# A change to a kernel

A Trainium2 kernel in raw Bass. Each change is traced through the code before it is run; then its result is given, and at the end why.

## The inputs

From the reference program:

~~~python
D_MODEL = 1024
BATCH = 1
SEQ = 256
DEPTH = 1
MEM_LEN = 256
NSA_HEAD_DIM = 64
NSA_WIDTH = D_MODEL // 2
NSA_HEADS = NSA_WIDTH // NSA_HEAD_DIM
NSA_KV_GROUPS = 2
NSA_Q_PER_KV = NSA_HEADS // NSA_KV_GROUPS
CMP_BLOCK = 32
CMP_STRIDE = 16
CMP_HIDDEN = 2 * NSA_HEAD_DIM
SLC_BLOCK = 64
SLC_TOPN = 16
SLC_QBLOCK = 64
WIN = 512
WIN_QBLOCK = 128
FORCE_SCORE = 1e4
HG_DK = 128
HG_DV = HG_DK
HG_HEADS = (D_MODEL - NSA_WIDTH) // HG_DK
HG_CHUNK = 64
XA_HEADS = 4
XA_HEAD_DIM = D_MODEL // XA_HEADS
PEER_HEADS = 8
PEER_NKEYS = 128
PEER_N_EXPERTS = PEER_NKEYS * PEER_NKEYS
PEER_DKEY = 128
PEER_TOPK = 16
PEER_TOKEN_BLOCK = 128
IN_SPLITS = (NSA_WIDTH,) + (NSA_KV_GROUPS * NSA_HEAD_DIM,) * 6 + (NSA_HEADS * 3,) + (HG_HEADS * HG_DK, HG_HEADS * HG_DK, HG_HEADS * HG_DV, HG_HEADS * HG_DV)
IN_COLS = sum(IN_SPLITS)
LN_EPS = 1e-5
NEG_INF = -1e30
DEEPNORM_ALPHA = (2.0 * DEPTH) ** 0.25
DEEPNORM_BETA = (8.0 * DEPTH) ** -0.25
_drawn_inputs = setup_inputs
def setup_inputs(seed: int = 0) -> dict:
    key = jax.random.key(seed)
    ks = jax.random.split(key, 18)
    def nrm(k, shape, scale):
        return jax.random.normal(k, shape, jnp.float32) * scale
    D = D_MODEL
    return {
        'x': nrm(ks[0], (BATCH, SEQ, D), 1.0),
        'mem': nrm(ks[1], (BATCH, MEM_LEN, D), 1.0),
        'w_in': nrm(ks[2], (DEPTH, D, IN_COLS), D ** -0.5),
        'cmp_pos': nrm(ks[3], (DEPTH, 2, CMP_BLOCK, NSA_HEAD_DIM), 0.1),
        'cmp_w1': nrm(ks[4], (DEPTH, 2, CMP_BLOCK * NSA_HEAD_DIM, CMP_HIDDEN), (CMP_BLOCK * NSA_HEAD_DIM) ** -0.5),
        'cmp_w2': nrm(ks[5], (DEPTH, 2, CMP_HIDDEN, NSA_HEAD_DIM), CMP_HIDDEN ** -0.5),
        'hgrn_lb_logits': nrm(ks[6], (DEPTH + 1, HG_HEADS, HG_DK), 0.5),
        'hgrn_norm_w': 1.0 + nrm(ks[7], (DEPTH, HG_HEADS, HG_DV), 0.02),
        'w_out': nrm(ks[8], (DEPTH, D, D), D ** -0.5 * DEEPNORM_BETA),
        'xa_wq': nrm(ks[9], (DEPTH, D, D), D ** -0.5),
        'xa_wkv': nrm(ks[10], (DEPTH, D, 2 * D), D ** -0.5),
        'xa_wo': nrm(ks[11], (DEPTH, D, D), D ** -0.5 * DEEPNORM_BETA),
        'peer_wq': nrm(ks[12], (DEPTH, D, PEER_HEADS * PEER_DKEY), D ** -0.5),
        'peer_subkeys': nrm(ks[13], (DEPTH, PEER_HEADS, 2, PEER_NKEYS, PEER_DKEY // 2), (PEER_DKEY // 2) ** -0.5),
        'peer_down': nrm(ks[14], (DEPTH, PEER_N_EXPERTS, D), D ** -0.5),
        'peer_up': nrm(ks[15], (DEPTH, PEER_N_EXPERTS, D), DEEPNORM_BETA),
        'ln_g': 1.0 + nrm(ks[16], (DEPTH, 3, D), 0.02),
        'ln_b': nrm(ks[17], (DEPTH, 3, D), 0.02),
    }
def setup_inputs(seed=0):
    import zlib
    import numpy as np
    out = dict(_drawn_inputs(seed))
    spreads = {}
    factors = {'hgrn_norm_w': 3.239}
    for name, (base, spread) in spreads.items():
        noise = np.random.default_rng([zlib.crc32(name.encode()), seed]).standard_normal(out[name].shape)
        drawn = base * np.exp(spread * noise) if base else spread * noise
        out[name] = jnp.asarray(drawn.astype(out[name].dtype))
    for name, factor in factors.items():
        out[name] = (out[name] * factor).astype(out[name].dtype)
    return out
~~~

## The kernel

This version passes the check below. Parts that the changes do not touch are left out, as marked.

~~~python
import numpy as np
import concourse.bass as bass
import concourse.mybir as mybir
FP32 = mybir.dt.float32
F32R = mybir.dt.float32r
BF16 = mybir.dt.bfloat16
U32 = mybir.dt.uint32
U16 = mybir.dt.uint16
ACT = mybir.ActivationFunctionType
ALU = mybir.AluOpType
AX = mybir.AxisListType
P = 128
D = 1024
S = 256
NT = S // P
KD = D // P
HD = 64
NH = 8
G = 2
REP = NH // G
CB, CS = 32, 16
NC = (S - CB) // CS + 1
HH = 4
XH = 4
PH = 8
TOPK = 16
NK = 128
E_TILES = NK * NK // P
ALPHA = 2.0 ** 0.25
EPS = 1e-5
VG = 2 * P + 3 * NH
RUNS = [("kc", "T", 1), ("vc", "T", 1), ("ks", "T", 1), ("kw", "T", 1), ("q", "T", 4), ("vg", "R", 1),
        ("hq", "T", HH), ("hf", "T", HH), ("hv", "R", 1), ("hg", "R", 1),
        ("mk", "T", KD), ("mv", "R", 2), ("wo", "R", 2), ("xq", "T", KD), ("xo", "R", 2), ("pq", "T", KD)]
def plan():
    tiles, at, use = [], {}, 0
    for name, kind, count in RUNS:
        at[name] = len(tiles)
        for i in range(count):
            if kind == "T":
                tiles.append((name, kind, i, 0, KD, P, True, True, use))
                use += 1
            else:
                cols = VG if name == "vg" else 512
                per = D // cols
                k = 0
                while k < KD:
                    m = min(per, KD - k)
                    tiles.append((name, kind, i, k, m, cols, k == 0, k + m == KD, use))
                    k += m
                use += NT
    return tiles, at, use
TILES, AT, USES = plan()
N1 = len(TILES)
DEPTH = 4
EARLY = 8
HALF = E_TILES // 2
VECTOR_READS = ("wo", "xo")
def consumers():
    count, out = [0, 0], []
    for name, kind, i, k0, m, cols, first, last, use in TILES:
        if first:
            v = int(name in VECTOR_READS)
            for _ in range(1 if kind == "T" else NT):
                count[v] += 1
                out.append((v, count[v]))
    return out, count
TAKEN, TAKEN_ALL = consumers()
UNITS = [(b, g, t) for b in range(2) for g in range(G) for t in range(NT)]
# ... lines 70 to 72 left out
    def gemm(k):
        nonlocal n
        for _ in range(k):
            out.append(("gemm", n))
            n += 1
# ... lines 78 to 112 left out
ORDER = order()
class Steps:
    def __init__(self, engine, semaphore):
        self.engine, self.semaphore, self.count = engine, semaphore, 0
    def __call__(self, instruction):
        instruction.then_inc(self.semaphore, 1)
        self.count += 1
    def wait(self):
        self.engine.wait_ge(self.semaphore, self.count)
def build(nc, a):
    from contextlib import ExitStack
    ctx = ExitStack()
    with ctx:
        base = -(-nc.sbuf_base // 32) * 32
        place = {"at": base}
        def sb(name, shape, dt=FP32, at=None):
            size = int(np.prod(shape[1:])) * {FP32: 4, F32R: 4, BF16: 2, U32: 4}[dt]
            size = -(-size // 32) * 32
            where = place["at"] if at is None else at
            if at is None:
                place["at"] += size
            return nc.alloc_sbuf_tensor_at(name, shape, dt, offset=where)
        def ps(name, shape, dt=FP32):
            return ctx.enter_context(nc.psum_tensor(name, shape, dt))
        def sem(name):
            return ctx.enter_context(nc.semaphore(name))
        ident = sb("ident", [P, P])
        identb = sb("identb", [P, P], BF16)
        iota = sb("iota", [P, P])
# ... lines 142 to 147 left out
        def raw_slot(i):
            at = place["at"]
            raw.append(sb(f"raw{i}", [P, D]))
            lo.append(sb(f"lo{i}", [P, D], F32R, at=at))
# ... lines 152 to 154 left out
        H = sb("H", [P, E_TILES, S])
# ... lines 156 to 160 left out
        chosen_s = sb("chosen_s", [P, PH * NT, TOPK])
        i1T = sb("i1T", [P, S])
        i2T = sb("i2T", [P, S])
        gT = sb("gT", [P, S])
        route_at = place["at"]
        unit_s = sb("unit_s", [P, 2, NK])
        unit_w = sb("unit_w", [P, 2, NK])
        unit_c = sb("unit_c", [P, 2, TOPK, TOPK])
        unit_m = sb("unit_m", [P, 2, TOPK])
        unit_i = sb("unit_i", [P, 2, TOPK], U32)
        unit_if = sb("unit_if", [P, 2, TOPK])
        unit_t = sb("unit_t", [P, TOPK])
        unit_p = sb("unit_p", [P, TOPK], U32)
        unit_ab = sb("unit_ab", [P, 2, TOPK], U32)
        unit_abf = sb("unit_abf", [P, 2, TOPK])
        iota16 = sb("iota16", [P, TOPK])
        gate_z = sb("gate_z", [P, PH * NT], at=route_at)
        hold_v = sb("hold_v", [P, 8])
        one2 = [sb(f"one2_{i}", [P, 4, NK]) for i in range(2)]
        one1 = [sb(f"one1_{i}", [P, 4, HALF]) for i in range(2)]
        assert place["at"] <= nc.sbuf_usable_end, place["at"] - nc.sbuf_usable_end
        ln_last = sb("ln_last", [P, 2, D], at=B_at)
        a_hi = [sb(f"act_hi{i}", [P, S], F32R, at=B_at + 8192 + 1024 * i) for i in range(4)]
        a_lo = [sb(f"act_lo{i}", [P, S], F32R, at=B_at + 12288 + 1024 * i) for i in range(4)]
        place["at"] = R_at
        for i in range(DEPTH, EARLY):
            raw_slot(i)
        o_hi = sb("o_hi", [P, KD, S], F32R)
        o_lo = sb("o_lo", [P, KD, S], F32R)
        ln_gb = sb("ln_gb", [P, 2, D])
        xk_at = place["at"]
        xk = sb("xk", [P, KD, S])
# ... lines 193 to 235 left out
        QF = sb("QF", [P, HH, S])
        KB = sb("KB", [P, HH, S])
# ... lines 238 to 264 left out
        hi_done, lo_done, tile_used = sem("hi_done"), sem("lo_done"), sem("tile_used")
# ... lines 266 to 269 left out
        split_hi, split_lo = sem("split_hi"), sem("split_lo")
        act_took, dve_took = sem("act_took"), sem("dve_took")
        took = (act_took, dve_took)
        blocks_ready, hidden_done, hidden_out, tanh_done, gelu_ready = (
            sem("blocks_ready"), sem("hidden_done"), sem("hidden_out"), sem("tanh_done"), sem("gelu_ready"))
        cmp_done, cmp_out = sem("cmp_done"), sem("cmp_out")
        s_done, max_done, exp_done, turned, probsT_ready, pv_done, combined = (
            sem("s_done"), sem("max_done"), sem("exp_done"), sem("turned"), sem("probsT_ready"),
            sem("pv_done"), sem("combined"))
        lb_exp, lb_max = sem("lb_exp"), sem("lb_max")
        att_zero, decay_ready, level_done, level_merged, factors_ready = (
            sem("att_zero"), sem("decay_ready"), sem("level_done"), sem("level_merged"), sem("factors_ready"))
        off_ready, read_done, read_out_ready, var_ready, std_ready, rec_ready = (
            sem("off_ready"), sem("read_done"), sem("read_out_ready"), sem("var_ready"), sem("std_ready"),
            sem("rec_ready"))
        turn_done, turn_hi, turn_lo = sem("turn_done"), sem("turn_hi"), sem("turn_lo")
        norm_ready = sem("norm_ready")
        score_done, score_out = sem("score_done"), sem("score_out")
        h_out, routed = sem("h_out"), sem("routed")
        shifted, gate_exp, gate_ready, index_done, index_out = (
            sem("shifted"), sem("gate_exp"), sem("gate_ready"), sem("index_done"), sem("index_out"))
        one_ready, gates_done, gated = sem("one_ready"), sem("gates_done"), sem("gated")
        act_hi, act_lo = sem("act_hi"), sem("act_lo")
        dve_step = sem("dve_step")
        block = ctx.enter_context(nc.Block())
        XU = len(UNITS) + NT
        def unit(u):
            if u < len(UNITS):
                b, g, t = UNITS[u]
                return b, g, t, REP, P * (t + 1)
            if u < XU:
                return 2, 0, u - len(UNITS), NH, NC
            return 3, 0, u - XU, XH, S
        @block.sync
        def _(sp):
            sp.dma_start(xT[:], a["xT"]).then_inc(x_in, 16)
            for n in range(N1):
                if n >= EARLY:
                    sp.wait_ge(tile_used, n - EARLY + 1)
                sp.dma_start(raw[n % EARLY][:], a["w_stream"][n]).then_inc(raw_in[n % EARLY], 16)
                if n == 3:
                    sp.dma_start(memT[:], a["memT"]).then_inc(mem_in, 16)
            def table(name, j, i, used):
                sp.wait_ge(tile_used, used)
                sp.dma_start(raw[(N1 + i) % DEPTH][:], a[name][j]).then_inc(table_in[i], 16)
            with sp.Fori(0, E_TILES // DEPTH) as it:
                for i in range(DEPTH):
# ... lines 317 to 325 left out
        def _(pool):
# ... lines 327 to 331 left out
            pool.dma_start(lb[:, 0:2, :], a["lb"]).then_inc(rec_in, 16)
            pool.dma_start(norm_w[:], a["norm_w"].broadcast_to([P, 512])).then_inc(rec_in, 16)
            for i, name in enumerate(("ln_g", "ln_b")):
                pool.dma_start(ln_gb[:, i, :], a[name][0:1, :].broadcast_to([P, D])).then_inc(ln_in, 16)
            pool.memset(att[:], 0.0).then_inc(att_zero, 1)
            pool.wait_ge(act_took, 2)
# ... lines 338 to 345 left out
            for i, name in enumerate(("ln_g", "ln_b")):
                pool.dma_start(ln_gb[:, i, :], a[name][1:2, :].broadcast_to([P, D])).then_inc(ln_in, 16)
            pool.dma_start(subk[:], a["subk"]).then_inc(subk_in, 16)
            pool.dma_start(iota16[:], a["iota16"]).then_inc(subk_in, 16)
            pool.wait_ge(h_out, E_TILES)
            for i, name in enumerate(("ln_g", "ln_b")):
                pool.dma_start(ln_last[:, i, :], a[name][2:3, :].broadcast_to([P, D])).then_inc(ln_in, 16)
        @block.scalar
        def _(act):
            def split(n):
                act.wait_ge(raw_in[n % EARLY], 16 * (n // EARLY + 1))
                if n >= DEPTH:
                    act.wait_ge(tile_used, n - DEPTH + 1)
                act.activation(hi[n % DEPTH][:], raw[n % EARLY][:], ACT.Copy).then_inc(hi_done, 1)
            def split_table(n, i, arrived):
                s = (N1 + i) % DEPTH
                act.wait_ge(table_in[i % DEPTH], arrived)
                act.wait_ge(tile_used, n - DEPTH + 1)
                act.activation(hi[s][:], raw[s][:], ACT.Copy).then_inc(hi_done, 1)
            def take(n):
                name, kind, i, k0, m, cols, first, last, use = TILES[n]
                if not last or name in VECTOR_READS:
                    return
                act.wait_ge(tile_used, n + 1)
                if kind == "T":
                    src = psG[use % 2][:, 0:S]
                    if name == "hf":
                        act.activation(Fa[:, i * S:(i + 1) * S], src, ACT.Tanh, scale=0.5).then_inc(act_took, 1)
                        return
                    if name == "pq" and i == 0:
                        act.wait_ge(turned, XU + NT)
                    dst = {"kc": kvc[:, 0, :], "vc": kvc[:, 1, :], "ks": kT[0][:], "kw": kT[1][:],
                           "q": qT[:, i % REP, :], "hq": hq[:, i % HH, :], "mk": xk[:, i, :], "xq": xq[:, i, :],
                           "pq": qryT[:, i, :]}[name]
                    act.activation(dst, src, ACT.Copy).then_inc(act_took, 1)
                    return
                for t in range(NT):
                    src = psG[(use + t) % 2]
                    if name == "vg":
                        act.activation(vg[:, t, 0:2 * P], src[:, 0:2 * P], ACT.Copy)
                        act.activation(vg[:, t, 2 * P:VG], src[:, 2 * P:VG], ACT.Tanh, scale=0.5).then_inc(act_took, 1)
                    elif name == "hv":
                        act.activation(hv[:, t, :], src[:], ACT.Copy).then_inc(act_took, 1)
                    elif name == "hg":
                        act.activation(hg[:, t, :], src[:], ACT.Copy)
                        act.activation(hg_t[:, t, :], src[:], ACT.Tanh, scale=0.5).then_inc(act_took, 1)
                    else:
                        act.activation(xv[:, t, i * 512:(i + 1) * 512], src[:], ACT.Copy).then_inc(act_took, 1)
            def exp_unit(u):
                b, g, t, heads, keys = unit(u)
# ... lines 396 to 403 left out
                for r in range(heads):
                    last = act.activation(probs[:, r * S:r * S + keys], psS[:, r * S:r * S + keys], ACT.Exp,
                                          bias=neg_max[:, u % 2, r:r + 1], scale=scale,
                                          accum_out=row_sum[:, u % 2, r:r + 1])
                last.then_inc(exp_done, 1)
            def take_probsT(u):
                b, g, t, heads, keys = unit(u)
                act.wait_ge(turned, u + 1)
                if u:
                    act.wait_ge(pv_done, u)
                if b == 2:
                    act.activation(probsT[0:NC, 0:NH * P], psT[0:NC, 0:NH * P], ACT.Copy).then_inc(probsT_ready, 1)
                else:
                    w = heads * P * (keys // P)
                    act.activation(probsT[:, 0:w], psT[:, 0:w], ACT.Copy).then_inc(probsT_ready, 1)
            act.wait_ge(x_in, 16)
            act.activation(o_hi[:], xT[:], ACT.Copy).then_inc(split_hi, 1)
            for n in range(DEPTH):
                split(n)
            act.wait_ge(lb_max, 1)
            act.activation(lb[:, 2:4, :], lb[:, 2:4, :], ACT.Exp).then_inc(lb_exp, 1)
            for what, i in ORDER:
                if what == "gemm":
                    if i + DEPTH < N1:
                        split(i + DEPTH)
                    else:
                        split_table(i + DEPTH, i + DEPTH - N1, 16 * ((i + DEPTH - N1) // DEPTH + 1))
                    take(i)
                    if i == AT["hq"]:
                        act.wait_ge(mem_in, 16)
                        act.activation(b_hi[:], memT[:], ACT.Copy).then_inc(split_hi, 1)
                elif what == "gelu":
                    act.wait_ge(hidden_done, 1)
                    act.activation(hx[:], psM[:, 0:2 * G * NC], ACT.Copy).then_inc(hidden_out, 1)
                    act.wait_ge(hidden_out, 2)
                    act.activation(hy[:], hy[:], ACT.Tanh, scale=(2 / np.pi) ** 0.5).then_inc(tanh_done, 1)
                elif what == "compressed":
                    act.wait_ge(cmp_done, 1)
                    act.activation(kcmp[:], psM[:, 128:128 + NC], ACT.Copy)
                    act.activation(vcmp[:], psM[0:NC, 256:256 + P], ACT.Copy).then_inc(cmp_out, 1)
                elif what == "scores":
                    exp_unit(i)
                elif what == "turn_probs":
                    take_probsT(i)
                elif what == "level" and i == 8:
                    act.wait_ge(level_done, 9)
                    act.activation(att_off[:], psS[:, 0:HH * P], ACT.Copy).then_inc(off_ready, 1)
                elif what == "read_out":
                    act.wait_ge(read_done, i + 1)
                    act.activation(oh[:, i, :], psO[:, i * 512:(i + 1) * 512], ACT.Copy).then_inc(read_out_ready, 1)
                elif what == "rms":
                    act.wait_ge(var_ready, 1)
# ... lines 456 to 458 left out
                    act.wait_ge(var_ready, 2 + w * NT + t)
                    act.activation(std[:, t, 0:1], mv[:, t, 1:2], ACT.Sqrt).then_inc(std_ready, 1)
                elif what == "turn":
                    t = i % 2
                    dst = o_hi if i // 2 % 2 == 0 else b_hi
                    act.wait_ge(turn_done, i + 1)
                    act.activation(dst[:, :, t * P:(t + 1) * P],
                                   (psS, psT)[t][:].rearrange("p (k c) -> p k c", c=P), ACT.Copy).then_inc(turn_hi, 1)
            for u in range(PH * NT):
                act.wait_ge(score_done, u + 1)
                act.activation(route_s[:, u, :], (psO, psS)[u % 4 // 2][:, u % 2 * 512:u % 2 * 512 + S], ACT.Copy).then_inc(score_out, 1)
            def activations(j, i):
                split_table(j + (N1 + DEPTH), i, (j + (DEPTH - i)) * (16 // DEPTH) + 16)
                act.activation(H[:, bass.ds(j, 1), :].rearrange("p a t -> p (a t)"), psG[i % 2][:, 0:S],
                               ACT.Gelu).then_inc(h_out, 1)
            with act.Fori(0, HALF // 8) as it:
                for i in range(8):
                    activations(it * 8 + i, i % DEPTH)
            act.wait_ge(shifted, 1)
            act.activation(chosen_s[:], chosen_s[:], ACT.Exp).then_inc(gate_exp, 1)
            for i in range(2):
                activations(HALF + i, i)
            act.wait_ge(index_done, 3)
            for q in range(3):
                act.activation((i1T, i2T, gT)[q][:], psO[:, q * S:(q + 1) * S], ACT.Copy).then_inc(index_out, 1)
            for i in range(2, 4):
                activations(HALF + i, i)
            with act.Fori(HALF // 4 + 1, E_TILES // 4) as it:
                for i in range(4):
                    activations(it * 4 + i, i)
            def round_act(j, slot, first=False):
                if not first:
                    act.wait_ge(tile_used, j + (N1 + E_TILES - 3))
                act.activation(a_hi[slot][:], H[:, bass.ds(j, 1), :].rearrange("p a t -> p (a t)"), ACT.Copy)\
                    .then_inc(act_hi, 1)
            def ahead(j, i):
                split_table(j + (N1 + E_TILES), i, (j + (E_TILES - i)) * (16 // DEPTH) + 16)
                round_act(j, i)
            act.wait_ge(gated, S // 4)
            for i in range(4):
                round_act(i, i, True)
            with act.Fori(1, HALF // 4) as it:
                for i in range(4):
                    ahead(it * 4 + i, i)
            act.wait_ge(gated, S // 2)
            with act.Fori(HALF // 4, E_TILES // 4) as it:
                for i in range(4):
                    ahead(it * 4 + i, i)
            for t in range(NT):
                act.wait_ge(var_ready, 2 + 2 * NT + t)
                act.activation(std2[:, t, 0:1], mv2[:, t, 1:2], ACT.Sqrt).then_inc(std_ready, 1)
        @block.vector
        def _(dve):
            step = Steps(dve, dve_step)
            def rest(n):
                dve.wait_ge(hi_done, n + 1)
                if n >= DEPTH:
                    dve.wait_ge(tile_used, n - DEPTH + 1)
                s = n % (EARLY if n < N1 else DEPTH)
                dve.tensor_tensor(lo[s][:], raw[s][:], hi[n % DEPTH][:].bitcast(FP32), ALU.subtract)\
                    .then_inc(lo_done, 1)
            def rest_table(n, i):
                dve.wait_ge(hi_done, n + 1)
                s = (N1 + i) % DEPTH
                dve.tensor_tensor(lo[s][:], raw[s][:], hi[s][:].bitcast(FP32), ALU.subtract)\
                    .then_inc(lo_done, 1)
            def add_residual(n):
                name, kind, i, k0, m, cols, first, last, use = TILES[n]
                if not last:
                    return
                src, dst = (x_tok, x1) if name == "wo" else (x1, x2)
                if name == "wo" and i == 0:
                    dve.wait_ge(xtok_in, 16)
                dve.wait_ge(tile_used, n + 1)
                for t in range(NT):
                    z = dst[:, t, i * 512:(i + 1) * 512]
                    dve.scalar_tensor_tensor(out=z, in0=src[:, t, i * 512:(i + 1) * 512], scalar=ALPHA,
                                             in1=psG[(use + t) % 2][:], op0=ALU.mult, op1=ALU.add)\
                        .then_inc(dve_took, 1)
                    dve.wait_ge(dve_took, TAKEN[use + t][1])
                    step(dve.bn_stats(stats[:, t, i, :], z))
            def variance(t, st, m):
                dve.bn_aggr(m[:, t, :], st[:, t, :, :].rearrange("p c s -> p (c s)")).then_inc(dve_step, 1)
                step.count += 1
                step.wait()
                dve.tensor_scalar(m[:, t, 1:2], m[:, t, 1:2], EPS, None, ALU.add).then_inc(var_ready, 1)
            def normalize(w, t, z, m, sd, rs, gb):
                dve.wait_ge(std_ready, 2 + w * NT + t)
                step(dve.reciprocal(rs[:, t, 0:1], sd[:, t, 0:1]))
                step.wait()
                step(dve.tensor_scalar(z, z, m[:, t, 0:1], rs[:, t, 0:1], ALU.subtract, ALU.mult))
                step.wait()
                dve.wait_ge(ln_in, 32 * (w + 1))
                step(dve.tensor_tensor(z, z, gb[:, 0, :], ALU.mult))
                step.wait()
                dve.tensor_tensor(z, z, gb[:, 1, :], ALU.add).then_inc(norm_ready, 1)
# ... lines 555 to 612 left out
            def lower_bound():
                dve.wait_ge(rec_in, 32)
                step(dve.tensor_tensor(lb[:, 4, :], lb[:, 0, :], lb[:, 1, :], ALU.max))
                step.wait()
                dve.tensor_tensor(lb[:, 2:4, :], lb[:, 0:2, :], lb[:, 4, :].unsqueeze(1).broadcast_to([P, 2, HH]),
                                  ALU.subtract).then_inc(lb_max, 1)
                dve.wait_ge(lb_exp, 1)
                step(dve.tensor_tensor(lb[:, 4, :], lb[:, 2, :], lb[:, 3, :], ALU.add))
                step.wait()
                step(dve.reciprocal(lb[:, 5, :], lb[:, 4, :]))
                step.wait()
                step(dve.tensor_tensor(lb[:, 6, :], lb[:, 2, :], lb[:, 5, :], ALU.mult))
                step.wait()
                step(dve.tensor_scalar(lb[:, 5, :], lb[:, 6, :], -0.5, 0.5, ALU.mult, ALU.add))
                step.wait()
                step(dve.tensor_tensor(lb[:, 7, :], lb[:, 6, :], lb[:, 5, :], ALU.add))
                step.wait()
            dve.wait_ge(split_hi, 1)
            dve.tensor_tensor(o_lo[:], xT[:], o_hi[:].bitcast(FP32), ALU.subtract).then_inc(split_lo, 1)
            for n in range(DEPTH):
                rest(n)
            lower_bound()
            for what, i in ORDER:
                if what == "gemm":
                    rest(i + DEPTH)
                    if TILES[i][0] in VECTOR_READS:
                        add_residual(i)
                    if i == AT["hq"]:
                        dve.wait_ge(split_hi, 2)
                        dve.tensor_tensor(b_lo[:], memT[:], b_hi[:].bitcast(FP32), ALU.subtract)\
                            .then_inc(split_lo, 1)
                        dve.wait_ge(act_took, TAKEN[TILES[AT["vg"]][8] + 1][1])
                        step(dve.tensor_scalar(gate[:], vg[:, :, 2 * P:VG], 1.0, 0.5, ALU.add, ALU.mult))
                    if i == AT["mk"]:
                        dve.wait_ge(act_took, TAKEN[TILES[AT["hg"]][8] + 1][1])
                        step(dve.tensor_scalar(hg_t[:], hg_t[:], 1.0, 0.5, ALU.add, ALU.mult))
                        step(dve.tensor_tensor(hg[:], hg[:], norm_w[:].unsqueeze(1).broadcast_to([P, NT, 512]),
                                               ALU.mult))
                        step.wait()
                        step(dve.tensor_tensor(hg[:], hg[:], hg_t[:], ALU.mult))
                elif what == "blocks":
                    dve.wait_ge(shift_in, 16 * 4)
                    dve.wait_ge(comp_in, 48)
                    for kv in range(2):
                        for g in range(G):
# ... lines 658 to 660 left out
                            last = dve.tensor_tensor(blk[:, kv, :, g * NC:(g + 1) * NC], src,
                                                     pos[:, kv, :].unsqueeze(2).broadcast_to([P, CB // 2, NC]),
                                                     ALU.add)
                    last.then_inc(blocks_ready, 1)
                elif what == "gelu":
                    dve.wait_ge(hidden_out, 1)
# ... lines 667 to 690 left out
                elif what == "level":
                    if 1 <= i <= 7:
                        L = 1 << (i - 1)
# ... lines 694 to 704 left out
                    if i <= 7:
# ... lines 706 to 711 left out
                        X = (psS, psT)[i % 2]
# ... lines 713 to 747 left out
            LOWEST = -3.0e38
            PER = 27
            dve.wait_ge(subk_in, 32)
            dve.wait_ge(score_out, PH * NT)
            step(dve.memset(hold_v[:], 0.0))
            step.wait()
            c0 = step.count
            with dve.Fori(0, HALF // 8) as it:
                mark = {"n": 0}
                def did(instruction):
                    instruction.then_inc(dve_step, 1)
                    mark["n"] += 1
                def mine():
                    dve.wait_ge(dve_step, it * (2 * PER) + (c0 + mark["n"]))
                    dve.tensor_copy(hold_v[:, 0:1], hold_v[:, 1:2])
                def ahead(i):
                    rest_table(it * 8 + (N1 + DEPTH + i), i)
                def best(values, spare, out_v, out_i):
                    did(dve.max(out_v[:, 0:8], values))
                    mine()
                    did(dve.max_index(out_i[:, 0:8], out_v[:, 0:8], values))
                    did(dve.match_replace(spare, out_v[:, 0:8], values, LOWEST))
                    mine()
                    did(dve.max(out_v[:, 8:16], spare))
                    mine()
                    did(dve.max_index(out_i[:, 8:16], out_v[:, 8:16], spare))
                def route(r):
                    u = it * 2 + r
                    ahead(4 * r)
                    did(dve.tensor_copy(unit_s[:].rearrange("p c n -> p (c n)"),
                                        route_s[:, bass.ds(u, 1), :].rearrange("p a n -> p (a n)")))
                    mine()
                    best(unit_s[:, 0, :], unit_w[:, 0, :], unit_m[:, 0, :], unit_i[:, 0, :])
                    best(unit_s[:, 1, :], unit_w[:, 1, :], unit_m[:, 1, :], unit_i[:, 1, :])
                    ahead(4 * r + 1)
                    mine()
                    did(dve.tensor_copy(unit_if[:], unit_i[:]))
# ... lines 785 to 802 left out
                    mine()
                    ahead(4 * r + 3)
                    for c in range(2):
                        did(dve.tensor_tensor(unit_c[:, c, :, :], unit_c[:, c, :, :],
                                              unit_if[:, c, :].unsqueeze(1).broadcast_to([P, TOPK, TOPK]), ALU.mult))
                    mine()
                    did(dve.tensor_reduce(chosen[:, 0, bass.ds(u, 1), :].rearrange("p a k -> p (a k)"),
                                          unit_c[:, 0, :, :], AX.X, ALU.add))
                    did(dve.tensor_reduce(chosen[:, 1, bass.ds(u, 1), :].rearrange("p a k -> p (a k)"),
                                          unit_c[:, 1, :, :], AX.X, ALU.add))
                    mine()
                route(0)
                route(1)
                assert mark["n"] == 2 * PER, mark
            step.count = c0 + PER * PH * NT
            step.wait()
            step(dve.tensor_copy(gate_z[:], chosen_s[:, :, 0]))
            step.wait()
            dve.tensor_tensor(chosen_s[:], chosen_s[:], gate_z[:].unsqueeze(2).broadcast_to([P, PH * NT, TOPK]),
                              ALU.subtract).then_inc(shifted, 1)
            rest_table(N1 + HALF + DEPTH, 0)
            dve.wait_ge(gate_exp, 1)
            step(dve.tensor_reduce(gate_z[:], chosen_s[:], AX.X, ALU.add))
            step.wait()
            step(dve.reciprocal(gate_z[:], gate_z[:]))
            step.wait()
            dve.tensor_tensor(chosen_s[:], chosen_s[:], gate_z[:].unsqueeze(2).broadcast_to([P, PH * NT, TOPK]),
                              ALU.mult).then_inc(gate_ready, 1)
            for i in range(1, 4):
                rest_table(N1 + HALF + DEPTH + i, i)
            def one_hot(g, slot, half, first=False):
                if not first:
                    dve.wait_ge(gates_done, g - 1)
                for i in range(4):
                    t = g * 4 + (i - half * S)
                    dve.tensor_scalar(one2[slot][:, i, :], iota[:], i2T[:, bass.ds(t, 1)], None, ALU.is_equal)
                    last = dve.tensor_scalar(one1[slot][:, i, :], iota[:, half * HALF:(half + 1) * HALF],
                                             i1T[:, bass.ds(t, 1)], gT[:, bass.ds(t, 1)], ALU.is_equal, ALU.mult)
                last.then_inc(one_ready, 1)
            def apply_gates(g, slot, half):
                dve.wait_ge(gates_done, g + 1)
                h = H[:, half * HALF:(half + 1) * HALF, bass.ds(g * 4 - half * S, 4)].rearrange("p j t -> p t j")
                dve.tensor_tensor(h, psO[:, slot * 512:slot * 512 + 4 * HALF].rearrange("p (t j) -> p t j", j=HALF),
                                  h, ALU.mult).then_inc(gated, 1)
            dve.wait_ge(index_out, 3)
            one_hot(0, 0, 0, True)
            for i in range(4):
                rest_table(N1 + HALF + 2 * DEPTH + i, i)
                one_hot(i + 1, (i + 1) % 2, 0, i == 0)
                if i == 0:
                    dve.wait_ge(h_out, HALF)
                apply_gates(i, i % 2, 0)
            with dve.Fori(1, HALF // 4 - 1) as it:
                for i in range(4):
                    rest_table(it * 4 + (N1 + HALF + 2 * DEPTH + i), i)
                    one_hot(it * 4 + (i + 1), (i + 1) % 2, 0)
                    apply_gates(it * 4 + i, i % 2, 0)
            for g in range(S // 4 - 4, S // 4):
                one_hot(g + 1, (g + 1) % 2, int(g + 1 == S // 4))
                apply_gates(g, g % 2, 0)
            def rest_act(j, slot, first=False):
                dve.wait_ge(act_hi, j + 1)
                if not first:
                    dve.wait_ge(tile_used, j + (N1 + E_TILES - 3))
                dve.tensor_tensor(a_lo[slot][:], H[:, bass.ds(j, 1), :].rearrange("p a t -> p (a t)"),
                                  a_hi[slot][:].bitcast(FP32), ALU.subtract).then_inc(act_lo, 1)
            for i in range(4):
                rest_act(i, i, True)
            dve.wait_ge(h_out, E_TILES)
            with dve.Fori(1, HALF // 4) as it:
                for i in range(4):
                    j = it * 4 + i
                    rest_act(j, i)
                    rest_table(j + (N1 + E_TILES), i)
                    one_hot(j + (HALF - 3), (i + 1) % 2, 1)
                    apply_gates(j + (HALF - 4), i % 2, 1)
            for g in range(S // 2 - 4, S // 2):
                if g + 1 < S // 2:
                    one_hot(g + 1, (g + 1) % 2, 1)
                apply_gates(g, g % 2, 1)
            with dve.Fori(HALF // 4, E_TILES // 4) as it:
                for i in range(4):
                    j = it * 4 + i
                    rest_act(j, i)
                    rest_table(j + (N1 + E_TILES), i)
            dve.wait_ge(tile_used, N1 + 2 * E_TILES)
            for t in range(NT):
                for c in range(2):
                    z = x2[:, t, c * 512:(c + 1) * 512]
                    step(dve.scalar_tensor_tensor(out=z, in0=z, scalar=ALPHA,
                                                  in1=(psS, psT)[t][:, c * 512:(c + 1) * 512],
                                                  op0=ALU.mult, op1=ALU.add))
                    step.wait()
                    step(dve.bn_stats(stats2[:, t, c, :], z))
                step.wait()
                variance(t, stats2, mv2)
                normalize(2, t, x2[:, t, :], mv2, std2, rstd2, ln_last)
        @block.tensor
        def _(pe):
            def three(out, hi_l, lo_l, hi_r, lo_r, start, stop):
                pe.matmul(out, hi_l, hi_r, start=start, stop=False)
                pe.matmul(out, hi_l, lo_r, start=False, stop=False)
                return pe.matmul(out, lo_l, hi_r, start=False, stop=stop)
            def gemm(n):
# ... lines 907 to 925 left out
                else:
                    for t in range(NT):
                        for kk in range(m):
                            cut = slice(kk * cols, (kk + 1) * cols)
                            k = k0 + kk
                            mm = three(psG[(use + t) % 2][:, 0:cols], act_hi_t[:, k, t * P:(t + 1) * P],
                                       act_lo_t[:, k, t * P:(t + 1) * P], hi[s][:, cut], lo[n % EARLY][:, cut],
                                       k == 0, k == KD - 1)
                mm.then_inc(tile_used, 1)
            def scores(u):
                b, g, t, heads, keys = unit(u)
# ... lines 937 to 1015 left out
            for what, i in ORDER:
# ... lines 1017 to 1040 left out
                elif what == "level":
# ... lines 1042 to 1048 left out
                    X = (psS, psT)[i % 2]
# ... lines 1050 to 1101 left out
            def down(j, i, first):
                n = j + N1
                s = (N1 + i) % DEPTH
                pe.wait_ge(lo_done, n + 1)
                if not first:
                    pe.wait_ge(h_out, j - 1)
                wh = hi[s][:].rearrange("p (k c) -> p k c", c=P)
                wl = lo[s][:].rearrange("p (k c) -> p k c", c=P)
                for k in range(KD):
                    mm = three(psG[i % 2][:, 0:S], wh[:, k, :], wl[:, k, :], b_hi[:, k, :], b_lo[:, k, :],
                               k == 0, k == KD - 1)
                mm.then_inc(tile_used, 1)
            def gates(g, slot, first=False):
                pe.wait_ge(one_ready, g + 1)
                if not first:
                    pe.wait_ge(gated, g - 1)
                for i in range(4):
                    mm = pe.matmul(psO[:, slot * 512 + i * HALF:slot * 512 + (i + 1) * HALF], one2[slot][:, i, :],
                                   one1[slot][:, i, :], start=True, stop=True)
                mm.then_inc(gates_done, 1)
            for j in range(4):
                down(j, j, j < 2)
# ... lines 1124 to 1148 left out
            def up(j, i, start, stop):
                pe.wait_ge(lo_done, j + (N1 + E_TILES + 1))
                pe.wait_ge(act_lo, j + 1)
                s = (N1 + i) % DEPTH
                for t in range(NT):
                    cut = slice(t * P, (t + 1) * P)
                    for left, right, st, sp in ((a_hi[i], hi[s], start, False), (a_hi[i], lo[s], False, False),
                                                (a_lo[i], hi[s], False, stop)):
                        for c in range(2):
                            mm = pe.matmul((psS, psT)[t][:, c * 512:(c + 1) * 512], left[:, cut],
                                           right[:, c * 512:(c + 1) * 512], start=st, stop=sp)
                mm.then_inc(tile_used, 1)
            def round_of(it):
                for i in range(4):
                    up(it * 4 + i, i, False, False)
                    gates(it * 4 + (HALF + i), i % 2)
# ... lines 1165 to 1179 left out
def tile_of(w):
    return w.reshape(KD, P, P).transpose(1, 0, 2).reshape(P, D)
# ... lines 1182 to 1189 left out
    for n, (name, kind, i, k0, m, cols, first, last, use) in enumerate(TILES):
# ... lines 1191 to 1213 left out
def kernel(x, mem, w_in, cmp_pos, cmp_w1, cmp_w2, hgrn_lb_logits, hgrn_norm_w, w_out,
# ... lines 1215 to 1241 left out
    aps = {k: nc.dram_tensor(f"in_{k}", v.shape, mybir.dt.from_np(v.dtype), kind="ExternalInput").ap()
           for k, v in arrays.items()}
    aps["out"] = nc.dram_tensor("out_x", (S, D), FP32, kind="ExternalOutput").ap()
# ... lines 1245 to 1248 left out
~~~

## The check

Each version is built for the chip and then run in the instruction-level simulator with its race detector on. The run must end, and the outputs must be finite and agree with the reference within bounds. A version can fail by a data race, a semaphore race, a deadlock, NaN or inf, wrong values, a read of memory that it has not written, or a refusal by the build. The simulator fills memory that was never written with NaN and refuses most reads of bytes that still belong to an earlier tile.

## Change 1, to the kernel above

~~~diff
--- before.py
+++ after.py
@@ -54,6 +54,7 @@
 N1 = len(TILES)
 DEPTH = 4
 EARLY = 8
+AHEAD = 3
 HALF = E_TILES // 2
 VECTOR_READS = ("wo", "xo")
 def consumers():
@@ -177,6 +178,7 @@
         gate_z = sb("gate_z", [P, PH * NT], at=route_at)
         hold_v = sb("hold_v", [P, 8])
         one2 = [sb(f"one2_{i}", [P, 4, NK]) for i in range(2)]
+        same1 = [sb(f"same1_{i}", [P, 4, HALF]) for i in range(2)]
         one1 = [sb(f"one1_{i}", [P, 4, HALF]) for i in range(2)]
         assert place["at"] <= nc.sbuf_usable_end, place["at"] - nc.sbuf_usable_end
         ln_last = sb("ln_last", [P, 2, D], at=B_at)
@@ -288,7 +290,8 @@
         h_out, routed = sem("h_out"), sem("routed")
         shifted, gate_exp, gate_ready, index_done, index_out = (
             sem("shifted"), sem("gate_exp"), sem("gate_ready"), sem("index_done"), sem("index_out"))
-        one_ready, gates_done, gated = sem("one_ready"), sem("gates_done"), sem("gated")
+        same_ready, one_ready, gates_done, gated = (
+            sem("same_ready"), sem("one_ready"), sem("gates_done"), sem("gated"))
         act_hi, act_lo = sem("act_hi"), sem("act_lo")
         dve_step = sem("dve_step")
         block = ctx.enter_context(nc.Block())
@@ -426,7 +429,7 @@
                 if what == "gemm":
                     if i + DEPTH < N1:
                         split(i + DEPTH)
-                    else:
+                    elif i + DEPTH < N1 + AHEAD:
                         split_table(i + DEPTH, i + DEPTH - N1, 16 * ((i + DEPTH - N1) // DEPTH + 1))
                     take(i)
                     if i == AT["hq"]:
@@ -468,42 +471,62 @@
                 act.wait_ge(score_done, u + 1)
                 act.activation(route_s[:, u, :], (psO, psS)[u % 4 // 2][:, u % 2 * 512:u % 2 * 512 + S], ACT.Copy).then_inc(score_out, 1)
             def activations(j, i):
-                split_table(j + (N1 + DEPTH), i, (j + (DEPTH - i)) * (16 // DEPTH) + 16)
                 act.activation(H[:, bass.ds(j, 1), :].rearrange("p a t -> p (a t)"), psG[i % 2][:, 0:S],
                                ACT.Gelu).then_inc(h_out, 1)
+            def ahead(j, i):
+                k = (i + AHEAD) % DEPTH
+                split_table(j + (N1 + AHEAD), i + AHEAD, (j + (AHEAD - k)) * (16 // DEPTH) + 16)
+            def scale_gates(g, slot, half):
+                act.wait_ge(same_ready, g + 1)
+                for i in range(4):
+                    last = act.activation(one1[slot][:, i, :], same1[slot][:, i, :], ACT.Copy,
+                                          scale=gT[:, bass.ds(g * 4 + (i - half * S), 1)])
+                last.then_inc(one_ready, 1)
             with act.Fori(0, HALF // 8) as it:
                 for i in range(8):
                     activations(it * 8 + i, i % DEPTH)
+                    ahead(it * 8 + i, i % DEPTH)
             act.wait_ge(shifted, 1)
             act.activation(chosen_s[:], chosen_s[:], ACT.Exp).then_inc(gate_exp, 1)
             for i in range(2):
                 activations(HALF + i, i)
+                ahead(HALF + i, i)
             act.wait_ge(index_done, 3)
             for q in range(3):
                 act.activation((i1T, i2T, gT)[q][:], psO[:, q * S:(q + 1) * S], ACT.Copy).then_inc(index_out, 1)
             for i in range(2, 4):
                 activations(HALF + i, i)
+                ahead(HALF + i, i)
+            scale_gates(0, 0, 0)
             with act.Fori(HALF // 4 + 1, E_TILES // 4) as it:
                 for i in range(4):
                     activations(it * 4 + i, i)
+                    scale_gates(it * 4 + (i + 1 - HALF - 4), (i + 1) % 2, 0)
+                    ahead(it * 4 + i, i)
+            for g in range(S // 4 - 3, S // 4 + 1):
+                scale_gates(g, g % 2, int(g == S // 4))
             def round_act(j, slot, first=False):
                 if not first:
                     act.wait_ge(tile_used, j + (N1 + E_TILES - 3))
                 act.activation(a_hi[slot][:], H[:, bass.ds(j, 1), :].rearrange("p a t -> p (a t)"), ACT.Copy)\
                     .then_inc(act_hi, 1)
-            def ahead(j, i):
-                split_table(j + (N1 + E_TILES), i, (j + (E_TILES - i)) * (16 // DEPTH) + 16)
+            def next_tile(j, i):
                 round_act(j, i)
+                ahead(j + (E_TILES - 4), i)
             act.wait_ge(gated, S // 4)
             for i in range(4):
                 round_act(i, i, True)
             with act.Fori(1, HALF // 4) as it:
                 for i in range(4):
-                    ahead(it * 4 + i, i)
+                    next_tile(it * 4 + i, i)
+                    scale_gates(it * 4 + (HALF - 3 + i), (i + 1) % 2, 1)
+            for g in range(S // 2 - 3, S // 2):
+                scale_gates(g, g % 2, 1)
             act.wait_ge(gated, S // 2)
             with act.Fori(HALF // 4, E_TILES // 4) as it:
                 for i in range(4):
-                    ahead(it * 4 + i, i)
+                    next_tile(it * 4 + i, i)
+            ahead(2 * E_TILES - 4, 0)
             for t in range(NT):
                 act.wait_ge(var_ready, 2 + 2 * NT + t)
                 act.activation(std2[:, t, 0:1], mv2[:, t, 1:2], ACT.Sqrt).then_inc(std_ready, 1)
@@ -634,7 +657,8 @@
             lower_bound()
             for what, i in ORDER:
                 if what == "gemm":
-                    rest(i + DEPTH)
+                    if i + DEPTH < N1 + AHEAD:
+                        rest(i + DEPTH)
                     if TILES[i][0] in VECTOR_READS:
                         add_residual(i)
                     if i == AT["hq"]:
@@ -761,7 +785,7 @@
                     dve.wait_ge(dve_step, it * (2 * PER) + (c0 + mark["n"]))
                     dve.tensor_copy(hold_v[:, 0:1], hold_v[:, 1:2])
                 def ahead(i):
-                    rest_table(it * 8 + (N1 + DEPTH + i), i)
+                    rest_table(it * 8 + (N1 + AHEAD + i), i + AHEAD)
                 def best(values, spare, out_v, out_i):
                     did(dve.max(out_v[:, 0:8], values))
                     mine()
@@ -820,7 +844,7 @@
             step.wait()
             dve.tensor_tensor(chosen_s[:], chosen_s[:], gate_z[:].unsqueeze(2).broadcast_to([P, PH * NT, TOPK]),
                               ALU.subtract).then_inc(shifted, 1)
-            rest_table(N1 + HALF + DEPTH, 0)
+            rest_table(N1 + HALF + AHEAD, AHEAD)
             dve.wait_ge(gate_exp, 1)
             step(dve.tensor_reduce(gate_z[:], chosen_s[:], AX.X, ALU.add))
             step.wait()
@@ -829,16 +853,17 @@
             dve.tensor_tensor(chosen_s[:], chosen_s[:], gate_z[:].unsqueeze(2).broadcast_to([P, PH * NT, TOPK]),
                               ALU.mult).then_inc(gate_ready, 1)
             for i in range(1, 4):
-                rest_table(N1 + HALF + DEPTH + i, i)
+                rest_table(N1 + HALF + AHEAD + i, i + AHEAD)
             def one_hot(g, slot, half, first=False):
                 if not first:
                     dve.wait_ge(gates_done, g - 1)
-                for i in range(4):
-                    t = g * 4 + (i - half * S)
-                    dve.tensor_scalar(one2[slot][:, i, :], iota[:], i2T[:, bass.ds(t, 1)], None, ALU.is_equal)
-                    last = dve.tensor_scalar(one1[slot][:, i, :], iota[:, half * HALF:(half + 1) * HALF],
-                                             i1T[:, bass.ds(t, 1)], gT[:, bass.ds(t, 1)], ALU.is_equal, ALU.mult)
-                last.then_inc(one_ready, 1)
+                t = g * 4 - half * S
+                dve.tensor_tensor(one2[slot][:], iota[:].unsqueeze(1).broadcast_to([P, 4, NK]),
+                                  i2T[:, bass.ds(t, 4)].unsqueeze(2).broadcast_to([P, 4, NK]), ALU.is_equal)
+                dve.tensor_tensor(same1[slot][:],
+                                  iota[:, half * HALF:(half + 1) * HALF].unsqueeze(1).broadcast_to([P, 4, HALF]),
+                                  i1T[:, bass.ds(t, 4)].unsqueeze(2).broadcast_to([P, 4, HALF]), ALU.is_equal)\
+                    .then_inc(same_ready, 1)
             def apply_gates(g, slot, half):
                 dve.wait_ge(gates_done, g + 1)
                 h = H[:, half * HALF:(half + 1) * HALF, bass.ds(g * 4 - half * S, 4)].rearrange("p j t -> p t j")
@@ -847,16 +872,16 @@
             dve.wait_ge(index_out, 3)
             one_hot(0, 0, 0, True)
             for i in range(4):
-                rest_table(N1 + HALF + 2 * DEPTH + i, i)
                 one_hot(i + 1, (i + 1) % 2, 0, i == 0)
                 if i == 0:
                     dve.wait_ge(h_out, HALF)
                 apply_gates(i, i % 2, 0)
+                rest_table(N1 + HALF + DEPTH + AHEAD + i, i + AHEAD)
             with dve.Fori(1, HALF // 4 - 1) as it:
                 for i in range(4):
-                    rest_table(it * 4 + (N1 + HALF + 2 * DEPTH + i), i)
                     one_hot(it * 4 + (i + 1), (i + 1) % 2, 0)
                     apply_gates(it * 4 + i, i % 2, 0)
+                    rest_table(it * 4 + (N1 + HALF + DEPTH + AHEAD + i), i + AHEAD)
             for g in range(S // 4 - 4, S // 4):
                 one_hot(g + 1, (g + 1) % 2, int(g + 1 == S // 4))
                 apply_gates(g, g % 2, 0)
@@ -873,7 +898,7 @@
                 for i in range(4):
                     j = it * 4 + i
                     rest_act(j, i)
-                    rest_table(j + (N1 + E_TILES), i)
+                    rest_table(j + (N1 + E_TILES - 1), i + AHEAD)
                     one_hot(j + (HALF - 3), (i + 1) % 2, 1)
                     apply_gates(j + (HALF - 4), i % 2, 1)
             for g in range(S // 2 - 4, S // 2):
@@ -884,7 +909,8 @@
                 for i in range(4):
                     j = it * 4 + i
                     rest_act(j, i)
-                    rest_table(j + (N1 + E_TILES), i)
+                    rest_table(j + (N1 + E_TILES - 1), i + AHEAD)
+            rest_table(N1 + 2 * E_TILES - 1, AHEAD)
             dve.wait_ge(tile_used, N1 + 2 * E_TILES)
             for t in range(NT):
                 for c in range(2):
~~~

### Trace

1. The diff, in order.
- New constant `AHEAD = 3`.
- New buffers `same1[0..1]`, `[P, 4, HALF]` fp32 in SBUF.
- New semaphore `same_ready`.
- ScalarE preamble: `split_table` runs only while `i + DEPTH < N1 + AHEAD`.
- `activations` loses its `split_table` line. New `ahead(j, i)` splits table tile j+3 after the Gelu. New `scale_gates` writes `one1` and increments `one_ready`.
- ScalarE loops gain `ahead` and `scale_gates`. The old `ahead` becomes `next_tile`, with a final `ahead(2 * E_TILES - 4, 0)`.
- VectorE: the `rest` guard matches, and `rest_table` indices shift by one.
- `one_hot` becomes two `tensor_tensor` instructions with broadcasts into `one2` and `same1`, incrementing `same_ready`. Some `rest_table` calls move after `apply_gates`, and one trailing call is added.

2. Constants. The runs give 8 + 3 + 8 + 4 + 4 + 8 + 8 + 8 + 8 + 8 + 8 = 75 tiles, so N1 = 75, E_TILES = 128, HALF = 64. The slot of table tile T is (75 + T) % 4.

3. Does every table tile get split exactly once? The preamble reaches n = 77, tiles 0 to 2. `ahead(0, 0)` gives n = 78, tile 3, k = 3, slot (75 + 3) % 4 = 2, `table_in[3]` >= (0 + 3 - 3) * 4 + 16 = 16. `ahead(1, 1)` gives tile 4, k = 0, threshold (1 + 3) * 4 + 16 = 32, its second arrival. The activation phase ends with `ahead(127)`, tile 130. `next_tile(4, 0)` calls `ahead(128, 0)`, tile 131. `next_tile(127, 3)` gives tile 254, and `ahead(252, 0)` gives tile 255. The sequence is complete and the arrival counts match.

4. Does VectorE follow the same sequence? The route loop covers tiles 3 to 66, the next four calls 67 to 70, and the four unrolled calls 71 to 74. The loop `it` = 1..14 covers 75 to 130, then j = 4..127 covers 131 to 254, and the last call is 255. Slots use `i + AHEAD`, matching ScalarE.

5. Which waits left with the removed line? In the old `activations(j, i)`, `split_table(j + (N1 + DEPTH), ...)` executed `act.wait_ge(tile_used, n - DEPTH + 1)` with n = j + 79, that is `tile_used >= j + 76`. `down(j)` raises `tile_used` to N1 + j + 1 = j + 76. So that wait also guaranteed that `down(j)` had finished writing `psG[j % 2]` before the Gelu read it.

6. Does a new wait replace it? `activations` now contains only `act.activation(H[...], psG[i % 2][:, 0:S], ACT.Gelu).then_inc(h_out, 1)`. The instruction before it in the loop is `ahead(j - 1)`, whose wait uses n = (j - 1) + 78, hence `tile_used >= j - 1 + 75 = j + 74`. That value covers `down(j - 2)` only.
- j = 0: `take(74)` waited for 75; 76 is needed. The later `score_done` waits concern the score matmuls, whose lines are left out, while the printed `down` increments only `tile_used`.
- j = 1: `ahead(0)` waits for 75; 77 is needed.
- j = 30: `ahead(29)` waits for 104; 106 is needed.
- j = 127: `ahead(126)` waits for 201; 203 is needed.
The gap is two tiles in each trip.

7. Could `table_in` or `hi_done` order it indirectly? `table_in` for tile j+2 comes from a DMA that depends on earlier tiles being used: that tile's slot was previously held by tile j-2. It cannot imply `down(j)`. ScalarE's strict FIFO orders only its own instructions and does not wait for TensorE. Nothing printed closes the pair of the `down(j)` matmul writes and the Gelu read of `psG[j % 2]`.

8. What happens on the bank? At j = 2, `down(2)` writes `psG[0]` once `h_out >= 1`, while `activations(2)` is gated only by `tile_used >= 76`, which is `down(0)`. ScalarE can read `psG[0]` during or before the 24 matmuls of `down(2)`. The Trainium skill's PSUM page says a TensorE write and a ScalarE read of one bank and quadrant together raise a collision.

9. The gate handshake. `scale_gates(0)` reads `gT`, which ScalarE wrote itself; VectorE waits `index_out >= 3` before `one_hot(0)` raises `same_ready`, so the chain closes that read. For `same1`, `one_hot(2)` waits `gates_done >= 1`, which follows `one_ready >= 1`, raised by `scale_gates(0)` after its read. The same wait protects `one1` and `one2`. `gates` waits `one_ready`, which lies behind `same_ready` on `one2`'s in-order writer. Every new buffer is ordered.

10. Are all groups scaled, in order? First phase: 0; the loop from `it` = 17 gives 1 to 60; the tail gives 61 to 64, with 64 in half 1. Second phase: `it` = 1, i = 0 gives 65; `it` = 15, i = 3 gives 124; the tail gives 125 to 127. The total is 128 groups, matching `one_hot`. The half-1 offset at g = 64 is 256 - 256 = 0, in bounds.

11. Is there a cycle around tile 70? VectorE needs `hi_done` for it before `one_hot(0)`. `ahead(67)` needs `tile_used >= 142`, which is `down(66)`, whose low part VectorE has already produced. TensorE's placement there is left out; the printed lines show no cycle.

12. New operands and space. The `is_equal` inputs and outputs are SBUF fp32 on VectorE, and each sits inside its tensor. `scale` as a `[P, 1]` pointer on an ACTIVATE is a form the skill's ScalarE page describes. `same1` adds 2 * 4 * 64 * 4 = 2048 bytes per partition; the total cannot be formed with allocations left out.

13. Weighing. Indices, counts and the gate handshake hold up. The one fault is the lost `tile_used >= j + 76` before the Gelu, met at the first `activations(0, 0)` and on every later trip. It is missing on every schedule, so the race detector is expected to report the unordered `psG` accesses before any value comparison. The residual risk to this letter is an earlier build refusal over space. The forecast is a data race on `psG`.

Verdict before the run: it fails with a data race (chance of passing: 3 in 100).

### Result

The version failed with a data race.

~~~text
PsumBankConflict: PSUM bank conflict (core 0): Activation READ(psG0) and the earlier PE WRITE(psG0) both use PSUM bank 0, partitions 0-31, and nothing orders them: the earlier instruction is PE instruction #1878 and engine Activation is only synchronized with PE instructions through #1860.
Prior Instruction I-5186 :  PE Matmult out=[dt.float32@psG0_set:[[512, 128], [1, 256]]] in=[dt.float32r@b_hi_53_set+1280:[[2048, 128], [1, 256]], dt.float32r@lo3_66_set+640:[[1024, 128], [1, 128]]] start_tensor_calc=False stop_tensor_calc=False tile_size=(128, 128) tile_position=(0, 0) 
Current Instruction I-973 : ACT Activation out=[dt.float32@H_67_set:R[Activation_tmp_971][[32768, 128], [1, 256]]] in=[dt.float32@psG0_set:[[512, 128], [1, 256]], 0, 1, 0] func=ActivationFunctionType.Gelu  update:S[h_out]++1
~~~

## Trying a fix

Steps 5 and 6 found it: Activation I-973, the Gelu, is ordered only through PE #1860, while #1878 writes psG0. Also, likely, `up(63)` precedes `gates(127)` but needs tile 191, which both engines prepare only after all gates: a deadlock, mended too.

~~~diff
--- before.py
+++ after.py
@@ -472,4 +472,5 @@
                 act.activation(route_s[:, u, :], (psO, psS)[u % 4 // 2][:, u % 2 * 512:u % 2 * 512 + S], ACT.Copy).then_inc(score_out, 1)
             def activations(j, i):
+                act.wait_ge(tile_used, j + (N1 + 1))
                 act.activation(H[:, bass.ds(j, 1), :].rearrange("p a t -> p (a t)"), psG[i % 2][:, 0:S],
                                ACT.Gelu).then_inc(h_out, 1)
@@ -521,4 +522,5 @@
                     next_tile(it * 4 + i, i)
                     scale_gates(it * 4 + (HALF - 3 + i), (i + 1) % 2, 1)
+            ahead(E_TILES + HALF - 4, 0)
             for g in range(S // 2 - 3, S // 2):
                 scale_gates(g, g % 2, 1)
@@ -526,6 +528,6 @@
             with act.Fori(HALF // 4, E_TILES // 4) as it:
                 for i in range(4):
-                    next_tile(it * 4 + i, i)
-            ahead(2 * E_TILES - 4, 0)
+                    round_act(it * 4 + i, i)
+                    ahead(it * 4 + (E_TILES - 3 + i), i + 1)
             for t in range(NT):
                 act.wait_ge(var_ready, 2 + 2 * NT + t)
@@ -902,4 +904,5 @@
                     one_hot(j + (HALF - 3), (i + 1) % 2, 1)
                     apply_gates(j + (HALF - 4), i % 2, 1)
+            rest_table(N1 + E_TILES + HALF - 1, AHEAD)
             for g in range(S // 2 - 4, S // 2):
                 if g + 1 < S // 2:
@@ -910,6 +913,5 @@
                     j = it * 4 + i
                     rest_act(j, i)
-                    rest_table(j + (N1 + E_TILES - 1), i + AHEAD)
-            rest_table(N1 + 2 * E_TILES - 1, AHEAD)
+                    rest_table(j + (N1 + E_TILES), i)
             dve.wait_ge(tile_used, N1 + 2 * E_TILES)
             for t in range(NT):
~~~

The new wait for `j + (N1 + 1)` is `down(j)`, whose tile was split by `ahead(j - 3)`, so each Gelu is ordered without a cycle. Tile 191 now needs only `up(59)` and comes before the last gates; tiles 192 to 255 follow once each, in order. No buffer is added. The left-out TensorE lines could still place a `down` too far ahead of its `gates`, which is the main risk of a deadlock. Chance of passing: 85 in 100.

The patched version passed the check.

The run confirms the restored wait, which cures the race; no chip ran the patched version. The other hunks rest on a guess at left-out TensorE order, "likely, `up(63)` precedes `gates(127)`": no run showed that deadlock or tested them alone. They give up the change's later split in the last loops and put the tail `scale_gates` behind tile 191's waits. "split by `ahead(j - 3)`" holds only from j = 3; the preamble splits tiles 0 to 2.

## Why change 1 failed

A read of a PSUM bank must be ordered after the last matmul that produces what it reads, directly or through a chain of waits. Before the change, `split_table(j + (N1 + DEPTH), ...)` stood ahead of the Gelu and its slot wait happened to be the count that the last matmul of `down(j)` raises.

A chip is exposed to the same fault: the Gelu can read an unfinished sum, or raise `PSUM_COLLISION` and mostly get wrong data, by the PSUM page. Not run.

The trace in hindsight. The forecast was right. Steps 5 and 6 decided it.

False: step 6, "The gap is two tiles in each trip". At j = 0 the waits are 75 against 76, a gap of one; from j = 1 the two-tile figure holds for the direct `tile_used` waits.

Step 13's "on every later trip" goes beyond the printed lines: `index_done` before j = 66 and `same_ready` in later trips could carry TensorE order, and part of TensorE's placement is left out. Step 11 rests on the same left-out part. Step 13's "The one fault" rests on that left-out part too: steps 3 and 4 count the tiles but never ask whether tile 191 is ready before `up(63)` needs it.

The pass of the patched version bears out the gate handshake, the space and step 11's finding of no cycle around tile 70, for the simulator.

To carry over. When a helper that contains a semaphore wait is moved behind a consumer or given a new index, recompute which producer count is still guaranteed before each access that the wait used to protect, the first trip included.
